# A change to a kernel

A Trainium2 kernel in raw Bass for eight cores. Each change is traced through the code before it is run; then its result is given, and at the end why.

## The inputs

From the reference program:

~~~python
D_MODEL = 1024
BATCH = 1
SEQ = 512
DEPTH = 1
CHUNK = 64
EPS = 1e-6
NEG_INF = -1e30
SSD_EXPAND = 2
D_SSD = SSD_EXPAND * D_MODEL
SSD_HEAD_DIM = 64
SSD_HEADS = D_SSD // SSD_HEAD_DIM
SSD_GROUPS = 4
SSD_STATE = 128
CONV_K = 4
CONV_DIM = D_SSD + 2 * SSD_GROUPS * SSD_STATE
ATTN_HEAD_DIM = 64
ATTN_HEADS = D_MODEL // ATTN_HEAD_DIM
ATTN_KV_HEADS = 4
ROPE_DIM = ATTN_HEAD_DIM // 4
ROPE_THETA = 500000.0
IDX_HEADS = 8
IDX_DIM = 64
DSA_MAX_TOPK = 256
QBLOCK = 128
IN_SIZES = (D_SSD, CONV_DIM, SSD_HEADS,
            ATTN_HEADS * ATTN_HEAD_DIM, ATTN_KV_HEADS * ATTN_HEAD_DIM, ATTN_KV_HEADS * ATTN_HEAD_DIM,
            IDX_HEADS * IDX_DIM, IDX_DIM, IDX_HEADS,
            D_MODEL, D_MODEL)
IN_DIM = sum(IN_SIZES)
PEER_HEADS = 8
PEER_TOPK = 16
N_KEYS = 128
N_EXPERTS = N_KEYS * N_KEYS
PEER_DKEY = 128
PEER_BLOCK = 128
kernel_name = "hybrid_ssd_dsa_peer_adaln_block"
~~~

The reference program's inputs, by name, type and shape, before any split over the cores:

~~~text
x: float32 [1, 512, 1024]
c: float32 [1, 1024]
positions: int32 [1, 512]
w_ada: float32 [1, 1024, 6144]
b_ada: float32 [1, 6144]
g_norm1: float32 [1, 1024]
g_norm2: float32 [1, 1024]
w_in: float32 [1, 1024, 9320]
conv_w: float32 [1, 4, 3072]
conv_b: float32 [1, 3072]
dt_bias: float32 [1, 32]
a_log: float32 [1, 32]
d_skip: float32 [1, 32]
g_ssd: float32 [1, 2048]
q_norm_g: float32 [1, 64]
k_norm_g: float32 [1, 64]
w_ssd_br: float32 [1, 2048, 1024]
w_attn_br: float32 [1, 1024, 1024]
w_out: float32 [1, 1024, 1024]
w_peer_q: float32 [1, 1024, 1024]
peer_subkeys: float32 [1, 8, 2, 128, 64]
peer_u: float32 [1, 16384, 1024]
peer_v: float32 [1, 16384, 1024]
~~~

## The kernel

This version passes the check below. Parts that the changes do not touch are left out, as marked.

~~~python
from contextlib import ExitStack
from itertools import islice
import numpy as np
import concourse.bass as bass
from concourse import mybir
P = 128
CORES = 8
T, D = 512, 1024
OWN = T // CORES
OWN0 = T - OWN
NT, NK = T // P, D // P
EPS = 1e-6
# ... lines 13 to 20 left out
HH = AH // 2
# ... lines 22 to 25 left out
PH, PK, NKEYS = 8, 16, 128
QH = PH // 2
# ... lines 28 to 30 left out
CW = 512
# ... lines 32 to 51 left out
def unit_names():
# ... lines 53 to 63 left out
    u += [("out", 4 * n + j) for n, j in OUT_UNITS] + [("pq", j) for j in range(8)]
# ... lines 65 to 80 left out
class Steps:
# ... lines 82 to 87 left out
    def wait(self, behind=0):
        if self.n > behind:
            self.eng.wait_ge(self.sem, self.n - behind)
def build(nc, A):
# ... lines 92 to 95 left out
    def at(name, shape, kb, dt=F):
        return nc.alloc_sbuf_tensor_at(name, shape, dt, offset=BASE + int(kb * KB))
# ... lines 98 to 106 left out
    ident, ones, tri, after = const("ident", [P, P]), const("ones", [P, P]), const("tri", [P, P]), const("after", [P, P])
    fold = const("fold", [P, P])
# ... lines 109 to 126 left out
    sm = const("sm", [P, 96])
# ... lines 128 to 133 left out
    xdec = at("xdec", [P, NT, CW], 85)
    btok = at("btok", [P, NT, SSD_G, SSD_N], 101)
    bT = at("bT", [P, SSD_G, T], 109)
    cacc, xsl = at("cacc", [P, 2, T], 93), at("xsl", [P, 2, T], 97)
    yT = at("yT", [P, NY, OWN], 125)
    rows1 = at("rows1", [P, 2, CW], 129)
    gt1, sh2 = rows1[:, 0], rows1[:, 1]
    whi = at("whi", [P, 2, UW], 117, R)
    wlo = [at("wlo0", [P, UW], 137, R), at("wlo1", [P, UW], 145, R)]
    ada = at("ada", [P, UW], 133)
    st = at("st", [P, CW], 141)
    mT = at("mT", [P, SSD_H, OWN], 149)
    kk = at("kk", [P, NT, KVH + 1, DH], 157)
    qq = at("qq", [P, HH + IH // 2, DH], 162)
    vt = at("vt", [P, NT, KVH * DH], 165)
    kT = at("kT", [P, 2, T], 169)
    kiT = at("kiT", [P, T], 175)
    qT = at("qT", [P, HH // 2, P], 173)
    qiT = at("qiT", [P, 2, P], 177)
    mb = at("mb", [P, T], 180)
    y = at("y", [P, D_SSD // 2], 182)
    z = at("z", [P, D_SSD // 2], 186)
    rr = at("rr", [P, SSD_H, OWN], 182)
    gs, ga = at("gs", [P, CW], 190), at("ga", [P, CW], 192)
    attn = at("attn", [P, HH * DH], 194)
    ctok = at("ctok", [P, CW], 192)
    cacC = at("cacC", [P, SSD_G, OWN], 190)
    adz = at("adz", [P, 2 * NT - 1, SSD_H], 143)
    cC = at("cC", [P, SSD_G, OWN], 206)
    cbm = at("cbm", [P, SSD_G, OWN], 192)
    hsq = at("hsq", [P, NT * KVH + HH, DH], 196)
    rot = at("rot", [P, 4, 32, ROT], 202)
    spl = at("spl", [P, 4, P], 141)
    rl = at("rl", [P, 4, T], 149)
    sco, work = at("sco", [P, T], 196), at("work", [P, T], 198)
    selm, eqm, cum = at("selm", [P, T], 200), at("eqm", [P, T], 202), at("cum", [P, T], 204)
    pm, pexp, pts = at("pm", [P, 2, T], 196), at("pexp", [P, 2, T], 200), at("pts", [P, 2, NT, P], 109)
    ytmp, ysq = at("ytmp", [P, CW], 204), at("ysq", [P, CW], 204)
    rows2 = at("rows2", [P, 4, CW], 157)
    sc2, gt2, g2, xh = (rows2[:, i] for i in range(4))
    attnT = at("attnT", [P, 4, P], 194)
    side = [at("side1", [P, UW], 175), side0, at("side2", [P, UW], 113)]
# ... lines 176 to 181 stand in the diff
    h2 = at("h2", [P, D], 186)
    cand, eqa = at("cand", [P, PK, PK], 190), at("eqa", [P, PK, PK], 191)
    v8, i8 = at("v8", [P, QH, 2, PK], 193), at("i8", [P, QH, 2, PK], 193.5, U32)
    if8 = at("if8", [P, QH, 2, PK], 197.5)
    sv, ci = at("sv", [P, QH, PK], 194.25), at("ci", [P, QH, PK], 194.5, U32)
    cab, cabf = at("cab", [P, 2, 8], 194.75, U32), at("cabf", [P, 2, 8], 195)
    sel, idxf = at("sel", [P, 2, 8], 195.25), at("idxf", [P, SLOTS], 195.5)
    idx = at("idx", [P, SLOTS], 196, U32)
    gsm = at("gsm", [P, QH, 4], 196.25)
    gex, dots, gel, coef = (at(n, [P, SLOTS], 196.5 + 0.25 * i) for i, n in enumerate(("gex", "dots", "gel", "coef")))
    place = at("place", [P, 8, OWN], 198)
    outh = at("outh", [P, CW], 200)
    row_kb = [4 * i for i in range(8)] + [85 + 4 * i for i in range(11)] + [32 + 4 * i for i in range(RING)]
    rows = [at(f"row{i}", [P, D], kb) for i, kb in enumerate(row_kb)]
    NB, OVER_RING = len(row_kb), len(row_kb) - RING
    ctx = ExitStack()
    with ctx:
        bank = [ctx.enter_context(nc.psum_tensor(f"bank{i}", [P, 512], F)) for i in range(8)]
        def sem(name):
            return ctx.enter_context(nc.semaphore(name))
        unit_in = [sem(f"unit_in{i}") for i in range(RING)]
        row_in = [sem(f"row_in{i}") for i in range(NB)]
        c_in, x_in, subk_in = sem("c_in"), [sem(f"x_in{i}") for i in range(NK // 2)], sem("subk_in")
        first_in, small_in = sem("first_in"), sem("small_in")
        unit_used, ada_used = sem("unit_used"), sem("ada_used")
        act_step, dve_step, pool_step = sem("act_step"), sem("dve_step"), sem("pool_step")
        consts_made, cond_done, mod_mm, mod_out = sem("consts_made"), sem("cond_done"), sem("mod_mm"), sem("mod_out")
        ada_out, x_scaled = sem("ada_out"), sem("x_scaled")
        kv_hi, kv_lo = sem("kv_hi"), sem("kv_lo")
        late_in, row_mm, row_out, row_added = sem("late_in"), sem("row_mm"), sem("row_out"), sem("row_added")
        row_scaled, h_hi = sem("row_scaled"), sem("h_hi")
        h_lo, w_hi, w_lo = sem("h_lo"), sem("w_hi"), sem("w_lo")
        sq_done, sq_pair, ssq_done, mean_done = sem("sq_done"), sem("sq_pair"), sem("ssq_done"), sem("mean_done")
        root_done, h_ready = sem("root_done"), sem("h_ready")
        kv_done, kv_out, small_done, small_out = sem("kv_done"), sem("kv_out"), sem("small_done"), sem("small_out")
        qi_done, qi_out, q_done, q_out = sem("qi_done"), sem("qi_out"), sem("q_done"), sem("q_out")
        rope_arg, rope_done, k_ready, q_ready = sem("rope_arg"), sem("rope_done"), sem("k_ready"), sem("q_ready")
        sp_dve, sp_act, ad_done = sem("sp_dve"), sem("sp_act"), sem("ad_done")
        c_done, c_first, c_conv, c_ready = sem("c_done"), sem("c_first"), sem("c_conv"), sem("c_ready")
        tile_done, tile_first, conv_done, silu_done = sem("tile_done"), sem("tile_first"), sem("conv_done"), sem("silu_done")
        suf_done, suf_exp, seg_done, seg_exp = sem("suf_done"), sem("suf_exp"), sem("seg_done"), sem("seg_exp")
        cb_done, m_done, w_done = sem("cb_done"), sem("m_done"), sem("w_done")
# ... lines 224 to 231 left out
        brs_done, bra_done, mg_done, quarters_done = sem("brs_done"), sem("bra_done"), sem("mg_done"), sem("quarters_done")
        quarters_out = sem("quarters_out")
        o_done, x1_done, x1_sq, ss2_done = sem("o_done"), sem("x1_done"), sem("x1_sq"), sem("ss2_done")
        h2_done, h2f_done, h2_out = sem("h2_done"), sem("h2f_done"), sem("h2_out")
        pq_done, pq_out, pqt_done, pqt_out = sem("pq_done"), sem("pq_out"), sem("pqt_done"), sem("pqt_out")
        sc_done, sc_out = sem("sc_done"), sem("sc_out")
        idx_ready, side_in, gexp_done, dot_done = sem("idx_ready"), sem("side_in"), sem("gexp_done"), sem("dot_done")
# ... lines 239 to 259 left out
        def lo_hi(t, h):
            return t[64 * h:64 * h + 64]
        @block.sync
        def _(sp):
# ... lines 264 to 294 left out
            for i in range(early, len(UNITS)):
# ... lines 296 to 307 left out
                if UNITS[i] == ("pq", 0):
                    sp.wait_ge(y_out, SSD_G)
                    sp.dma_start(subk[:], A["subkeys"].rearrange("p (h n) -> p h n", n=NKEYS)).then_inc(subk_in, 16)
# ... lines 311 to 315 left out
        def _(pool):
            step = Steps(pool, pool_step)
            for t, v in ((eps, EPS), (ident, 0.0), (ones, 1.0), (tri, 1.0), (after, 1.0), (fold, 0.0)):
                step(pool.memset(t[:], v))
            step(pool.iota(iota16[:], [[1, PK]], base=0, channel_multiplier=0, allow_small_or_imprecise_dtypes=True))
            step.wait()
# ... lines 322 to 327 left out
            for off in (0, 64, -64):
                step.wait()
                step(pool.affine_select(out=fold[:], in_=fold[:], compare_op=ALU.not_equal, fill=1.0, base=off,
                                        pattern=[[-1, P]], channel_multiplier=1))
            step.wait()
            pool.sem_inc(consts_made, 1)
# ... lines 334 to 353 left out
            for n, (table, s) in enumerate(GATHERS):
                if table == "U" and s % 8 == 0:
                    pool.wait_ge(idx_ready, s // 8 + 1)
                if n == OVER_RING:
                    pool.wait_ge(pq_done, QH)
# ... lines 359 to 368 left out
        def _(act):
# ... lines 370 to 377 left out
            step(act.activation(sm[:, 95:96], eps[:], ACT.Sqrt))
            act.wait_ge(ssq_done, 1)
            act.activation(rms[:, 0], bank[7][:], ACT.Sqrt, scale=1.0 / D, bias=eps[:]).then_inc(root_done, 1)
            def high_part(u):
# ... lines 382 to 389 left out
                act.activation(whi[:, m % 2], unit(u), ACT.Copy).then_inc(w_hi, 1)
            tile_unit = list(SPLIT)
            def kv_high(j):
# ... lines 393 to 395 left out
                act.activation(whi[:, j % 2], unit(("kv", j)), ACT.Copy).then_inc(kv_hi, 1)
            for n in range(NK // 2):
                act.wait_ge(ada_used, 4 * n + 4)
                act.activation(acc[:, n % 2], bank[5 + n % 2][:, 0:AC // 2], ACT.Copy).then_inc(ada_out, 1)
                if n == 0:
                    kv_high(0)
                else:
                    act.wait_ge(mod_out, n + 1)
                    for k in (2 * n, 2 * n + 1):
                        act.activation(xT[:, k], xT[:, k], ACT.Copy, scale=a1[:, k:k + 1]).then_inc(x_scaled, 1)
                for k in (2 * n, 2 * n + 1):
                    act.wait_ge(h_ready, k + 1)
                    act.activation(hTh[:, k], xT[:, k], ACT.Copy).then_inc(h_hi, 1)
                if n + 1 < NK // 2:
                    kv_high(n + 1)
            act.activation(h_last[:], xT[:, :, T - P:], ACT.Copy).then_inc(h_hi, 1)
            high_part(tile_unit[0])
            for t in range(NT):
                act.wait_ge(kv_done, NK // 2 + t)
                act.activation(kk[:, t, 0:KVH].rearrange("p h d -> p (h d)"), bank[t][:, 0:256], ACT.Copy).then_inc(kv_out, 1)
                act.activation(vt[:, t], bank[t][:, 256:512], ACT.Copy).then_inc(kv_out, 1)
# ... lines 417 to 421 left out
            act.activation(sm[:, 32:48], sm[:, 0:16], ACT.Sqrt).then_inc(root_done, 1)
            sm4 = bank[4][:, 0:NT * 96].rearrange("p (t c) -> p t c", t=NT)
            act.wait_ge(small_done, 1)
            act.activation(kk[:, :, KVH], sm4[:, :, SSD_H:96], ACT.Copy).then_inc(small_out, 1)
            act.activation(dt[:], sm4[:, :, 0:SSD_H], ACT.Copy).then_inc(small_out, 1)
            act.wait_ge(qi_done, 1)
            act.activation(qq[:, HH:].rearrange("p h d -> p (h d)"), bank[5][:, 0:256], ACT.Copy).then_inc(qi_out, 1)
            act.activation(wi[:], bank[5][:, 256:260], ACT.Copy, scale=float(IH ** -0.5)).then_inc(qi_out, 1)
# ... lines 430 to 450 left out
            def tp_evac(n):
                act.wait_ge(tp_done, n + 1)
                w = 256 if n == 4 else 512
                act.activation(tp_dst[n], bank[TP_BANK[n]][:, 0:w], ACT.Copy).then_inc(tp_out, 1)
# ... lines 455 to 459 left out
            act.activation(qq[:, 0:HH].rearrange("p h d -> p (h d)"), bank[6][:], ACT.Copy).then_inc(q_out, 1)
            act.wait_ge(mean_done, 2)
            act.activation(sm[:, 48:56], sm[:, 16:24], ACT.Sqrt).then_inc(root_done, 1)
            first_tap(1)
            act.wait_ge(c_done, 1)
            act.activation(ctok[:], bank[3][:], ACT.Copy).then_inc(c_first, 1)
# ... lines 466 to 485 left out
            for h in range(2):
                act.activation(lo_hi(eacs, h), lo_hi(bank[3], h)[:, 96 + 16 * h:112 + 16 * h], ACT.Exp).then_inc(suf_exp, 1)
            silu(3)
            def scaled_row(j):
                if j % NK:
                    wait_unit(act, ("row", j))
                    act.activation(unit(("row", j)), unit(("row", j)), ACT.Copy, scale=cT[:, j % NK:j % NK + 1]).then_inc(row_scaled, 1)
# ... lines 493 to 498 left out
            def state_copy(g):
# ... lines 500 to 502 left out
                act.activation(st[:], bank[5][:], ACT.Copy).then_inc(st_out, 1)
            def y_square(g):
# ... lines 505 to 508 left out
                act.activation(ysq[p0], y[p0, CW * (g % 2):CW * (g % 2) + CW], ACT.Square,
                               accum_out=sm[p0, 64 + g:65 + g]).then_inc(ysq_done, 1)
            def y_sqrt(g):
                p0 = slice(64 * (g // 2), 64 * (g // 2) + 64)
                act.wait_ge(ysq_done, g + 1)
                act.activation(sm[p0, 72 + g:73 + g], sm[p0, 64 + g:65 + g], ACT.Sqrt, scale=1.0 / CW, bias=eps[p0]).then_inc(root_done, 1)
            def y_transposed(g):
                act.wait_ge(yt_done, g + 1)
                act.activation(yT[:, 4 * g:4 * g + 4].rearrange("p j t -> p (j t)"), bank[6][:, 0:256], ACT.Copy).then_inc(yt_out, 1)
            def own_product(i):
                dst = (z[:, 0:CW], z[:, CW:], gs[:], ga[:])[i]
                act.wait_ge(own_done, i + 1)
                act.activation(dst, bank[3][:], ACT.Silu if i < 2 else ACT.Sigmoid).then_inc(own_out, 1)
            for t in range(NY):
                a = t - ATTN0
                if 0 <= a < HH:
                    act.wait_ge(negmax, a + 1)
                    if a >= 2:
                        act.wait_ge(pt_done, a - 1)
                    act.activation(pexp[:, a % 2], pm[:, a % 2], ACT.Exp, bias=sm[:, 16 + a:17 + a],
                                   accum_out=sm[:, 24 + a:25 + a]).then_inc(exp_done, 1)
                if a == HH + 1:
                    act.wait_ge(quarters_done, 1)
                    act.activation(attnT[:].rearrange("p j c -> p (j c)"), bank[4][:], ACT.Copy).then_inc(quarters_out, 1)
                if t and t % 4 == 0:
                    own_product(t // 4 - 1)
                if t >= 6 and t % 4 == 2:
                    y_square((t - 6) // 4)
                first_tap(4 + t)
                if t == 1:
                    for n in range(5, 9):
                        tp_evac(n)
                if 0 <= a < HH:
                    act.wait_ge(pt_done, a + 1)
                    if a >= 2:
                        act.wait_ge(pv_done, a - 1)
                    act.activation(pts[:, a % 2].rearrange("p t c -> p (t c)"), bank[4][:], ACT.Copy).then_inc(pt_out, 1)
                if t >= 5 and t % 4 == 1:
                    state_copy((t - 5) // 4)
                silu(4 + t)
                for j in range(2 * t + 2, min(2 * t + 4, 4 * NK)):
                    scaled_row(j)
                if t >= 6 and t % 4 == 2:
                    y_sqrt((t - 6) // 4)
                if t >= 7 and t % 4 == 3:
                    y_transposed((t - 7) // 4)
            own_product(3)
            state_copy(3)
            y_square(3)
            y_sqrt(3)
            y_transposed(3)
            for i in range(2):
# ... lines 561 to 582 stand in the diff
                    act.wait_ge(h2f_done, 1)
                    for h in range(2):
                        act.activation(h2[:, CW * h:CW * h + CW], bank[h][:], ACT.Copy).then_inc(h2_out, 1)
            def best_exp(j):
                act.wait_ge(idx_ready, 2 * j + 2)
                act.activation(gex[:, PK * j:PK * j + PK], sv[:, j], ACT.Exp, bias=gsm[:, j, 0:1],
                               accum_out=gsm[:, j, 1:2]).then_inc(gexp_done, 1)
            def gelu(j):
                act.wait_ge(dot_done, PK * j + PK)
                act.activation(gel[:, PK * j:PK * j + PK], dots[:, PK * j:PK * j + PK], ACT.Gelu).then_inc(gelu_done, 1)
            def places(j):
                act.wait_ge(coef_done, j + 1)
                for s in range(PK * j, PK * j + PK):
                    if s >= 8:
                        act.wait_ge(row_used, s - 7)
                    act.activation(place[:, s % 8], fold[:, 0:OWN], ACT.Copy, scale=coef[:, s:s + 1]).then_inc(placed, 1)
            best_exp(0)
            best_exp(1)
            for j in range(QH):
                gelu(j)
                if j + 2 < QH:
                    best_exp(j + 2)
                places(j)
        @block.vector
        def _(dve):
            step = Steps(dve, dve_step)
            def do(ins):
                step(ins)
                step.wait()
            def normalise(k):
                step(dve.tensor_tensor(xT[:, k], xT[:, k], rms[:, 1], ALU.mult))
            def kv_low(j):
                dve.wait_ge(kv_hi, j + 1)
                dve.tensor_tensor(wlo[j % 2][:], unit(("kv", j)), whi[:, j % 2].bitcast(F), ALU.subtract).then_inc(kv_lo, 1)
            def h_tiles(n):
                ks = slice(2 * n, 2 * n + 2)
                tp = bank[5 + n % 2][:, AC // 2:].rearrange("p (i f k c) -> p f k i c", i=2, f=2, k=2)[:, :, :, :, 0]
                dve.wait_ge(mod_mm, n + 1)
                do(dve.tensor_tensor(part[:], tp[:, 0], bada[:, ks], ALU.add))
                do(dve.tensor_tensor(mod[:, ks], tp[:, 1], part[:], ALU.add))
                do(dve.scalar_tensor_tensor(a1[:, ks], mod[:, ks, 1], 1.0, g1[:, ks], ALU.add, ALU.mult))
                dve.sem_inc(mod_out, 1)
                def shifted(k):
# ... lines 626 to 661 left out
            step.wait()
# ... lines 663 to 673 left out
            dve.sem_inc(rope_arg, 2)
            NKH = NT * KVH
            def head_norm(blocks, c0, n, gain):
# ... lines 677 to 679 left out
                step.wait()
                do(dve.tensor_reduce(sm[:, c0:c0 + n], hsq[:, c0:c0 + n], AX.X, ALU.add))
                do(dve.tensor_scalar(sm[:, c0:c0 + n], sm[:, c0:c0 + n], 1.0 / DH, EPS, ALU.mult, ALU.add))
                dve.sem_inc(mean_done, 1)
                dve.wait_ge(root_done, 2 if c0 == 0 else 3)
                do(dve.reciprocal(sm[:, c0:c0 + n], sm[:, 32 + c0:32 + c0 + n]))
                for x3, c in blocks:
                    m = x3.shape[1]
                    step(dve.tensor_tensor(x3, x3, sm[:, c:c + m].unsqueeze(2).to_broadcast([P, m, DH]), ALU.mult))
                step.wait()
                for x3, c in blocks:
                    step(dve.tensor_tensor(x3, x3, gain[:].unsqueeze(1).to_broadcast([P, x3.shape[1], DH]), ALU.mult))
                step.wait()
            def rope(blocks):
# ... lines 694 to 699 left out
                step.wait()
# ... lines 701 to 704 left out
                step.wait()
# ... lines 706 to 710 left out
            dve.sem_inc(k_ready, 1)
# ... lines 712 to 719 left out
            dve.sem_inc(sp_dve, 1)
# ... lines 721 to 731 left out
            dve.sem_inc(ad_done, 1)
# ... lines 733 to 744 left out
            def index_scores():
# ... lines 746 to 752 left out
                dve.sem_inc(ixs_done, 1)
            def index_mask():
                dve.wait_ge(fold_done, 1)
                do(dve.tensor_tensor(sco[:], bank[6][:], mask[:], ALU.mult))
                dve.sem_inc(ixm_done, 1)
# ... lines 758 to 761 left out
            def top_rounds(a, b):
                for r in range(a, b):
                    o = slice(8 * r, 8 * r + 8)
                    if r == 0:
                        for h in range(2):
                            c = slice(h * T // 2, h * T // 2 + T // 2)
                            step(dve.max(lo_hi(best, h)[:, o], lo_hi(sco, h)[:, c]))
                        step.wait()
                        for h in range(2):
                            c = slice(h * T // 2, h * T // 2 + T // 2)
                            step(dve.match_replace(lo_hi(keys, h), lo_hi(best, h)[:, o], lo_hi(sco, h)[:, c], -3e38))
                        step.wait()
# ... lines 774 to 777 left out
            def threshold():
                for h in range(2):
                    step(dve.tensor_copy(lo_hi(other, h), lo_hi(best, 1 - h)[:, ::-1]))
                step.wait()
                do(dve.tensor_tensor(other[:, 1:], best[:, 0:TOPK - 1], other[:, 1:], ALU.min))
                do(dve.tensor_reduce(sm[:, 7:8], work[:, T // 2 + TOPK - 1:], AX.X, ALU.max))
            def select():
                do(dve.tensor_scalar(selm[:], sco[:], sm[:, 7:8], 0.0, ALU.is_gt, ALU.add, accum_out=sm[:, 8:9]))
                do(dve.tensor_scalar(eqm[:], sco[:], sm[:, 7:8], None, ALU.is_equal))
                do(dve.tensor_tensor_scan(cum[:], eqm[:], eqm[:], 0.0, ALU.add, ALU.max))
                do(dve.tensor_scalar(sm[:, 9:10], sm[:, 8:9], -1.0, float(TOPK), ALU.mult, ALU.add))
            def select_rest():
                do(dve.scalar_tensor_tensor(cum[:], cum[:], sm[:, 9:10], eqm[:], ALU.is_le, ALU.mult))
# ... lines 791 to 802 left out
            dve.sem_inc(q_ready, 1)
# ... lines 804 to 824 left out
            step.wait()
            dve.sem_inc(w_done, 1)
# ... lines 827 to 834 left out
            def state_in(n):
# ... lines 836 to 849 left out
                step.wait()
                dve.sem_inc(xt_out, 1)
            def group(g):
                p0 = slice(64 * (g // 2), 64 * (g // 2) + 64)
                return p0, slice(CW * (g % 2), CW * (g % 2) + CW), [sm[p0, c + g:c + g + 1] for c in (64, 68, 72, 76)]
            def y_in(g):
# ... lines 856 to 862 left out
                dve.sem_inc(y_out, 1)
# ... lines 864 to 871 left out
            def attention_out():
                dve.wait_ge(exp_done, HH)
                do(dve.reciprocal(sm[:, 32:40], sm[:, 24:32]))
                dve.wait_ge(pv_done, HH)
                dve.tensor_tensor(attn[:].rearrange("p (e j d) -> p e j d", e=2, j=4), bank[7][:].rearrange("p (e j d) -> p e j d", e=2, j=4),
                                  sm[:, 32:40].rearrange("p (j e) -> p e j", e=2).unsqueeze(3).to_broadcast([P, 2, 4, DH]),
                                  ALU.mult).then_inc(attn_done, 1)
            for t in range(NY):
                a = t - ATTN0
                if 0 <= a < HH:
                    dve.wait_ge(s_done, a + 1)
                    if a >= 2:
                        dve.wait_ge(exp_done, a - 1)
                    do(dve.tensor_tensor_reduce(out=pm[:, a % 2], in0=bank[4][:], in1=mb[:], scale=DH ** -0.5, scalar=-3e38,
                                                op0=ALU.add, op1=ALU.max, accum_out=sm[:, 8 + a:9 + a]))
                    dve.tensor_scalar(sm[:, 16 + a:17 + a], sm[:, 8 + a:9 + a], -1.0, None, ALU.mult).then_inc(negmax, 1)
                if a == HH:
                    attention_out()
                if t >= 6 and t % 4 == 2:
                    y_in((t - 6) // 4)
                if t >= 7 and t % 4 == 3:
                    y_norm((t - 7) // 4)
                if t == 0:
                    own_pairs()
                if t - 1 in ROW_TILES:
                    dve.wait_ge(late_in, 16 * N_LATE)
                    n = ROW_TILES.index(t - 1)
                    mod_row((gt1, sh2, sc2)[n], 6, n + 1)
                conv(4 + t)
                if t:
                    state_in(t - 1)
                if t < 3:
                    top_rounds(*(FIRST_ROUNDS + (TOPK // 8 - FIRST_ROUNDS) * n // 3 for n in (t, t + 1)))
                if t == 3:
                    threshold()
                    select()
                if t == 4:
                    select_rest()
            state_in(15)
            y_in(3)
            y_norm(3)
            dve.wait_ge(own_out, 4)
            dve.wait_ge(bra_done, 1)
            do(dve.tensor_tensor(mgt[:], bank[0][:], ga[:], ALU.mult))
            for i, c in enumerate((slice(0, 256), slice(256, CW))):
                dve.wait_ge(brs_done, i + 1)
                do(dve.tensor_tensor(mg[:, c], bank[1 + i][:, 0:256], gs[:, c], ALU.mult))
                dve.tensor_tensor(mg[:, c], mg[:, c], mgt[:, c], ALU.add).then_inc(mg_done, 1)
            mod_row(gt2, 7, 4)
            dve.wait_ge(row_out, 3)
            do(dve.scalar_tensor_tensor(sc2[:], sc2[:], 1.0, g2[:], ALU.add, ALU.mult))
            for i in range(2):
                c = slice(256 * i, 256 * i + 256)
                dve.wait_ge(*((o_done, 1) if i else (unit_used, PE_ORDER["out", 3] + 1)))
# ... lines 926 to 942 stand in the diff
                c = cand[:].rearrange("p a b -> p (a b)")[:, 0:n * n]
                do(dve.tensor_tensor(c.rearrange("p (a b) -> p a b", a=n), v8[:, j, 0, 0:n].unsqueeze(2).to_broadcast([P, n, n]),
                                     v8[:, j, 1, 0:n].unsqueeze(1).to_broadcast([P, n, n]), ALU.add))
                return c
            def pick(j, b, row, n, bits):
                o = slice(8 * b, 8 * b + 8)
                do(dve.max(sv[:, j, o], row))
                do(dve.max_index(ci[:, j, o], sv[:, j, o], row))
                step(dve.tensor_scalar(cab[:, 0], ci[:, j, o], bits, None, ALU.logical_shift_right))
                do(dve.tensor_scalar(cab[:, 1], ci[:, j, o], n - 1, None, ALU.bitwise_and))
                do(dve.tensor_copy(cabf[:], cab[:]))
                q = eqa[:].rearrange("p a b -> p (a b)")[:, 0:PK * n]
                q3 = q.rearrange("p (a b) -> p a b", a=PK)
                q4 = q.rearrange("p (e k j) -> p e k j", e=2, k=8)
                do(dve.tensor_tensor(q3, cabf[:].rearrange("p e k -> p (e k)").unsqueeze(2).to_broadcast([P, PK, n]),
                                     iota16[:, 0:n].unsqueeze(1).to_broadcast([P, PK, n]), ALU.is_equal))
                do(dve.tensor_tensor(q4, q4, if8[:, j, :, 0:n].unsqueeze(2).to_broadcast([P, 2, 8, n]), ALU.mult))
                do(dve.tensor_reduce(sel[:].rearrange("p e k -> p (e k)"), q3, AX.X, ALU.add))
                c = slice(PK * j + 8 * b, PK * j + 8 * b + 8)
# ... lines 962 to 971 stand in the diff
                step.wait()
                best_of(j, 1)
                row = sums(j, PK)
                do(dve.match_replace(row, sv[:, j, 0:8], row, -3e38))
                pick(j, 1, row, PK, 4)
            def choose(j):
                choose_first(j)
                choose_rest(j)
            def products(j):
                if j == 0:
                    dve.wait_ge(h2_out, 2)
                for s in range(PK * j, PK * j + PK):
                    n = GATHER_AT["U", s]
                    dve.wait_ge(row_in[n % NB], 16 * (n // NB + 1))
                    r = rows[n % NB][:]
                    dve.tensor_tensor_reduce(out=r, in0=r, in1=h2[:], scale=1.0, scalar=0.0, op0=ALU.mult, op1=ALU.add,
                                             accum_out=dots[:, s:s + 1]).then_inc(dot_done, 1)
            def weights(j):
                c = slice(PK * j, PK * j + PK)
                dve.wait_ge(gexp_done, j + 1)
                do(dve.reciprocal(gsm[:, j, 2:3], gsm[:, j, 1:2]))
                dve.wait_ge(gelu_done, j + 1)
                dve.scalar_tensor_tensor(coef[:, c], gel[:, c], gsm[:, j, 2:3], gex[:, c], ALU.mult, ALU.mult).then_inc(coef_done, 1)
            choose(0)
            choose(1)
            products(0)
            choose(2)
            weights(0)
            products(1)
            choose(3)
            weights(1)
            products(2)
            weights(2)
            products(3)
            weights(3)
            dve.wait_ge(row_used, SLOTS)
            do(dve.tensor_tensor(outh[:], bank[2][:], gt2[:], ALU.mult))
            dve.tensor_tensor(outh[:], outh[:], x1[:], ALU.add).then_inc(out_made, 1)
        @block.tensor
        def _(pe):
            pe.wait_ge(consts_made, 1)
            for k in range(0, NK, 2):
# ... lines 1014 to 1016 left out
            def mod_row(r, b):
                pe.wait_ge(row_added, NK * (r + 1))
                for h in range(2):
                    ins = pe.matmul(lo_hi(bank[b], h), ones[:, 0:64], ada[:, CW * h:CW * h + CW], start=True, stop=True)
# ... lines 1021 to 1023 left out
            def pair(name, j, units, lhs, b, width=CW):
# ... lines 1025 to 1027 left out
                for a in range(n):
                    k = n * (j % units) + a
                    for h in range(2):
                        ins = pe.matmul(lo_hi(b, h)[:, 0:width], lhs(k), w[:, a, h], start=(k == 0), stop=(k == n * units - 1))
# ... lines 1032 to 1094 left out
            for h in range(2):
                for k in range(NK):
                    ins = pe.matmul(lo_hi(bank[5], h)[:, 256:260], own(k), w_small[:, k, 96 + 4 * h:100 + 4 * h],
# ... lines 1098 to 1110 left out
            def prep_t(n):
                o = bank[TP_BANK[n]]
                if n == 2:
                    for t in range(NT):
                        for e in range(2):
                            ins = pe.matmul(lo_hi(o, e)[:, t * P:(t + 1) * P], kk[:, t, KVH], ident[:], start=True, stop=True)
                elif n < 5:
                    for i in range((4, 4, 0, 4, 2)[n]):
                        src = kk[:, i, 2 * n:2 * n + 2] if n < 2 else qq[:, 2 * i:2 * i + 2] if n == 3 else qq[:, HH + 2 * i:HH + 2 * i + 2]
                        ins = pe.transpose(o[:, i * P:(i + 1) * P], src.rearrange("p h d -> p (h d)"), ident[:])
# ... lines 1121 to 1153 left out
            for n in range(4):
                e = slice(64 * (n % 2), 64 * (n % 2) + 64)
                for h in range(2):
                    ins = pe.matmul(lo_hi(bank[2 + n], h), qiT[e, n // 2, 64 * h:64 * h + 64], kiT[e], start=True, stop=True)
# ... lines 1158 to 1162 left out
            pe.matmul(bank[6][:], fold[:], sco[:], start=True, stop=True).then_inc(fold_done, 1)
# ... lines 1164 to 1167 left out
            for h in range(2):
                ins = pe.matmul(lo_hi(bank[3], h)[:, 0:P], tri[64:128, 64:128], ad[64:128].rearrange("p t h -> p (t h)"),
# ... lines 1170 to 1195 left out
            def y_mm(g):
# ... lines 1197 to 1201 left out
                o5, o6 = lo_hi(bank[5], g // 2), lo_hi(bank[6], g // 2)
# ... lines 1203 to 1207 left out
            def y_t(g):
                p0 = slice(64 * (g // 2), 64 * (g // 2) + 64)
                pe.wait_ge(yn_done, g + 1)
                for f in range(4):
                    c = CW * (g % 2) + P * f
                    ins = pe.transpose(bank[6][:, OWN * f:OWN * f + OWN], y[p0, c:c + P], ident[p0, p0])
                ins.then_inc(yt_done, 1)
            def scores(n):
# ... lines 1216 to 1220 left out
                for h in range(2):
                    ins = pe.matmul(lo_hi(bank[4], h), qT[e, n // 2, 64 * h:64 * h + 64], kT[e, h], start=True, stop=True)
# ... lines 1223 to 1228 left out
            def values(n):
                pe.wait_ge(pt_out, n + 1)
                e, j = n % 2, n // 2
                for h in range(2):
                    o = lo_hi(bank[7], h)[:, (4 * e + j) * DH:(4 * e + j + 1) * DH]
# ... lines 1234 to 1238 left out
            def quarters(o, src, js=range(4)):
                for j in js:
                    ins = pe.transpose(o[:, j * P:(j + 1) * P], src[:, j * P:(j + 1) * P], ident[:])
                ins.then_inc(quarters_done, 1)
            def by_quarter(x):
                return lambda k: x[:, k % 4, 64 * (k // 4):64 * (k // 4) + 64]
            for t in range(NY):
# ... lines 1246 to 1277 left out
                if 0 <= a < HH:
                    values(a)
                if t >= 5 and t % 4 == 1:
                    y_mm(g)
                if a == HH:
                    pe.wait_ge(attn_done, 1)
                    quarters(bank[4], attn)
            pe.wait_ge(quarters_out, 1)
            pe.wait_ge(conv_done, 19)
            for j in range(4):
                pair("br_a", j, 8, by_quarter(attnT), bank[0])
            x_t(15)
            for j in range(4, 8):
                pair("br_a", j, 8, by_quarter(attnT), bank[0])
            state(3)
            def br_s(j, parts):
                wait_unit(pe, ("br_s", j))
                w = unit(("br_s", j)).rearrange("p (h c) -> p h c", h=2)
                for i in parts:
                    for h in range(2):
                        ins = pe.matmul(lo_hi(bank[1 + i], h)[:, 0:256], yT[:, j], w[:, h, 256 * i:256 * i + 256], start=(j == 0), stop=(j == 15))
                if 1 in parts:
                    free("br_s", j, ins)
                return ins
            pe.wait_ge(yt_out, 3)
            pe.wait_ge(conv_done, 20)
            for j in range(3):
                br_s(j, (0, 1))
            y_mm(3)
            for j in range(3, 10):
                br_s(j, (0, 1))
            y_t(3)
            for j in range(10, 12):
                br_s(j, (0, 1))
            pe.wait_ge(yt_out, 4)
            for j in range(12, 16):
                ins = br_s(j, (0,))
            ins.then_inc(brs_done, 1)
            for j in range(12, 16):
                br_s(j, (1,))
            pe.wait_ge(own_out, 4)
            pe.wait_ge(mg_done, 1)
            quarters(bank[5], mg, (0, 1))
# ... lines 1321 to 1340 stand in the diff
                pe.wait_ge(pq_out, j + 1)
                pe.transpose(bank[4 + j % 2][:, 0:P], pq[:, j * P:(j + 1) * P], ident[:]).then_inc(pqt_done, 1)
            def key_scores(j):
                pe.wait_ge(pqt_out, j + 1)
                if j:
                    pe.wait_ge(sc_out, 2 * j)
                for e in range(2):
                    k = slice(64 * e, 64 * e + 64)
                    for h in range(2):
                        ins = pe.matmul(lo_hi(bank[6 + e], h)[:, 0:NKEYS], pqT[k, j, 64 * h:64 * h + 64], subk[k, QH * h + j],
# ... lines 1351 to 1368 stand in the diff
                        p0 = slice(64 * h, 64 * h + 64)
                        ins = pe.matmul(bank[h][:], fold[p0], h2h[p0], start=True, stop=True)
# ... lines 1371 to 1377 stand in the diff
                pe.wait_ge(row_in[n % NB], 16 * (n // NB + 1))
                for h in range(2):
                    ins = pe.matmul(lo_hi(bank[2], h), place[:, s % 8], rows[n % NB][:, CW * h:CW * h + CW],
                                    start=(s == 0), stop=(s == SLOTS - 1))
                ins.then_inc(row_used, 1)
def lay_out(inp):
    a = {k: np.asarray(v) for k, v in inp.items()}
    col = lambda v: np.ascontiguousarray(v.reshape(-1, P).T)
    w_in = a["w_in"][0]
    def block(w):
        return [w[256 * j:256 * j + 256].reshape(2, P, CW).transpose(1, 0, 2).reshape(P, UW) for j in range(NK // 2)]
    def tiles(w):
        return [w[:, P * j:P * j + P].reshape(NK, P, P).transpose(1, 0, 2).reshape(P, UW) for j in range(4)]
    def pair(lo, hi):
        width = lo.shape[1]
        n = UW // (2 * width)
        w = np.stack([lo, hi], axis=1)
        return [w[n * P * j:n * P * (j + 1)].reshape(n, P, 2, width).transpose(1, 0, 2, 3).reshape(P, UW)
                for j in range(w.shape[0] // (n * P))]
    def halves(w):
        n = w.shape[1] // 2
        return pair(w[:, :n], w[:, n:])
    order = [4 * e + j for j in range(4) for e in range(2)]
    wq = w_in[:, C_Q:C_Q + AH * DH].reshape(D, 2, HH, DH)[:, :, order].reshape(D, AH * DH)
    cols = lambda c, n=CW: w_in[:, c:c + n]
    parts = {"kv": block(cols(C_K)), "qi": halves(cols(C_QI)), "q": halves(wq), "c": block(cols(C_C)), "b": tiles(cols(C_B)),
             "gs": halves(cols(C_G, D)), "ga": halves(cols(C_G + D, D)), "br_s": halves(a["w_ssd_br"][0]),
             "br_a": halves(a["w_attn_br"][0]), "out": [u for i in range(2) for u in pair(*(a["w_out"][0][:, c + 256 * i:c + 256 * i + 256] for c in (0, CW)))]}
    heads = a["w_peer_q"][0].reshape(2, 2, 2, P, 2, QH, P).transpose(5, 1, 3, 0, 2, 4, 6)
    parts["pq"] = [heads[j, i].reshape(P, UW) for j in range(QH) for i in range(2)]
    for b in range(SSD_G):
        parts[f"xs{b}"] = tiles(cols(C_XS + CW * b))
    for i in range(2):
        parts[f"z{i}"] = pair(cols(C_Z + CW * i), cols(C_Z + D + CW * i))
    w_ada = a["w_ada"][0]
    first = w_ada[:, :THIRD].reshape(4, 2, P, 2, NK // 2, 2, P).transpose(4, 0, 2, 1, 5, 3, 6)
    parts["ada0"] = [first[n, i].reshape(P, UW) for n in range(NK // 2) for i in range(4)]
    parts["row"] = [w_ada[P * k:P * k + P, THIRD + UW * i:THIRD + UW * i + UW] for i in range(4) for k in range(NK)]
    small = np.concatenate([cols(C_DT, SSD_H), cols(C_KI, DH), cols(C_WI, IH)], axis=1)
    by_half = lambda v: np.repeat(v.reshape(2, -1), OWN, axis=0)
    b_rows = a["b_ada"][0, THIRD:].reshape(4, D)
    wide = lambda v: np.broadcast_to(v.reshape(1, -1), (P, v.size))
    packed = {
# ... lines 1421 to 1423 left out
    shared = {
# ... lines 1425 to 1427 left out
        "subkeys": a["peer_subkeys"][0].transpose(1, 3, 0, 2).reshape(P, PH * NKEYS),
# ... lines 1429 to 1433 left out
    for c in range(CORES):
# ... lines 1435 to 1437 left out
        at = np.zeros(T, pos.dtype)
# ... lines 1439 to 1442 left out
        half = x[n - OWN:n].reshape(OWN, 2, CW).transpose(1, 0, 2).reshape(P, CW)
# ... lines 1444 to 1448 left out
def kernel(**inputs):
# ... lines 1450 to 1454 left out
    aps["out"] = nc.dram_tensor("out", (P, CW), mybir.dt.float32, kind="ExternalOutput").ap()
    build(nc, aps)
    r = run_bass_kernel_spmd(nc, maps, core_ids=list(range(CORES)))
    outs = [r.results[c]["out"].reshape(2, OWN, CW).transpose(1, 0, 2).reshape(OWN, D) for c in range(CORES)]
    return np.ascontiguousarray(np.concatenate(outs))[None]
~~~

## The check

Each version is built for the chip and then run in the instruction-level simulator with its race detector on. The run must end, and the outputs must be finite and agree with the reference within bounds. A version can fail by a data race, a semaphore race, a deadlock, NaN or inf, wrong values, a read of memory that it has not written, or a refusal by the build. The simulator fills memory that was never written with NaN and refuses most reads of bytes that still belong to an earlier tile.

## Change 1, to the kernel above

~~~diff
--- before.py
+++ after.py
@@ -176,6 +176,7 @@
     mg, mgt, mgT = at("mg", [P, CW], 173), at("mgt", [P, CW], 175), at("mgT", [P, 4, P], 178)
     x1, h2h, h2T = at("x1", [P, CW], 165), at("h2h", [P, CW], 167), at("h2T", [P, 4, P], 169)
     x1sq = at("x1sq", [P, CW], 171)
+    gh, gT, sh2T = at("gh", [P, CW], 180), at("gT", [P, 4, P], 190), at("sh2T", [P, 4, P], 192)
     subk = at("subk", [P, PH, NKEYS], 149)
     pq, pqT = at("pq", [P, CW], 171), at("pqT", [P, QH, P], 173)
     sc = at("sc", [P, QH, 2, NKEYS], 182)
@@ -561,22 +562,31 @@
                 act.wait_ge(quarters_done, 2 + i)
                 act.activation(mgT[:, 2 * i:2 * i + 2].rearrange("p j c -> p (j c)"), bank[(5, 3)[i]][:, 256 * i:256 * i + 256],
                                ACT.Copy).then_inc(quarters_out, 1)
+            act.wait_ge(quarters_done, 4)
+            act.activation(sh2T[:].rearrange("p j c -> p (j c)"), bank[1][:], ACT.Copy).then_inc(quarters_out, 1)
             for i in range(2):
                 act.wait_ge(x1_done, i + 1)
                 act.activation(x1sq[:, 256 * i:256 * i + 256], x1[:, 256 * i:256 * i + 256], ACT.Square,
                                accum_out=sm[:, 80 + i:81 + i]).then_inc(x1_sq, 1)
+                act.wait_ge(quarters_done, 5 + i)
+                act.activation(gT[:, 2 * i:2 * i + 2].rearrange("p j c -> p (j c)"), bank[(5, 7)[i]][:, 256 * i:256 * i + 256],
+                               ACT.Copy).then_inc(quarters_out, 1)
             act.wait_ge(ss2_done, 1)
             act.activation(sm[:, 82:83], bank[3][:, 0:1], ACT.Sqrt, scale=1.0 / D, bias=eps[:]).then_inc(root_done, 1)
-            for i in range(2):
-                act.wait_ge(quarters_done, 4 + i)
-                act.activation(h2T[:, 2 * i:2 * i + 2].rearrange("p j c -> p (j c)"), bank[(5, 7)[i]][:, 256 * i:256 * i + 256],
-                               ACT.Copy).then_inc(quarters_out, 1)
             for j in range(QH):
-                act.wait_ge(pq_done, j + 1)
-                act.activation(pq[:, j * P:(j + 1) * P], bank[j][:, 0:P], ACT.Copy).then_inc(pq_out, 1)
+                if j:
+                    act.wait_ge(pq_done, j + 1)
+                    act.activation(pq[:, j * P:(j + 1) * P], bank[j][:, 0:P], ACT.Copy).then_inc(pq_out, 1)
                 act.wait_ge(pqt_done, j + 1)
                 act.activation(pqT[:, j], bank[4 + j % 2][:, 0:P], ACT.Copy).then_inc(pqt_out, 1)
+                if j == 0:
+                    for i in range(2):
+                        act.wait_ge(quarters_done, 7 + i)
+                        act.activation(h2T[:, 2 * i:2 * i + 2].rearrange("p j c -> p (j c)"), bank[(1, 3)[i]][:, 256 * i:256 * i + 256],
+                                       ACT.Copy).then_inc(quarters_out, 1)
                 act.wait_ge(sc_done, j + 1)
+                if j == 0:
+                    act.wait_ge(h2_done, 5)
                 act.activation(sc[:, j, 0], bank[6][:, 0:NKEYS], ACT.Copy).then_inc(sc_out, 1)
                 act.activation(sc[:, j, 1], bank[7][:, 0:NKEYS], ACT.Copy).then_inc(sc_out, 1)
                 if j == 1:
@@ -926,17 +936,22 @@
                 do(dve.tensor_tensor(x1[:, c], bank[(6, 4)[i]][:, 0:256], gt1[:, c], ALU.mult))
                 do(dve.tensor_tensor(x1[:, c], x1[:, c], xh[:, c], ALU.add))
                 dve.sem_inc(x1_done, 1)
-            do(dve.tensor_tensor(h2h[:], x1[:], sc2[:], ALU.mult))
+                do(dve.tensor_tensor(gh[:, c], x1[:, c], sc2[:, c], ALU.mult))
+                dve.sem_inc(h2_done, 1)
             dve.wait_ge(root_done, 8)
             do(dve.reciprocal(sm[:, 83:84], sm[:, 82:83]))
             for c in (slice(0, 256), slice(256, CW)):
-                dve.scalar_tensor_tensor(h2h[:, c], h2h[:, c], sm[:, 83:84], sh2[:, c], ALU.mult, ALU.add).then_inc(h2_done, 1)
+                dve.scalar_tensor_tensor(h2h[:, c], gh[:, c], sm[:, 83:84], sh2[:, c], ALU.mult, ALU.add).then_inc(h2_done, 1)
+            dve.wait_ge(pq_done, 1)
+            do(dve.tensor_copy(pq[:, 0:P], bank[2][:, 0:P]))
+            dve.scalar_tensor_tensor(pq[:, 0:P], bank[0][:, 0:P], sm[:, 83:84], pq[:, 0:P], ALU.mult, ALU.add).then_inc(pq_out, 1)
             def best_of(j, b):
+                src = [bank[6 + e][:, 0:NKEYS] for e in range(2)] if j == b == 0 else [sc[:, j, e] for e in range(2)]
                 for e in range(2):
-                    step(dve.max(v8[:, j, e, 8 * b:8 * b + 8], sc[:, j, e]))
+                    step(dve.max(v8[:, j, e, 8 * b:8 * b + 8], src[e]))
                 step.wait()
                 for e in range(2):
-                    step(dve.max_index(i8[:, j, e, 8 * b:8 * b + 8], v8[:, j, e, 8 * b:8 * b + 8], sc[:, j, e]))
+                    step(dve.max_index(i8[:, j, e, 8 * b:8 * b + 8], v8[:, j, e, 8 * b:8 * b + 8], src[e]))
                 step.wait()
                 step(dve.tensor_copy(if8[:, j, :, 8 * b:8 * b + 8], i8[:, j, :, 8 * b:8 * b + 8]))
             def sums(j, n):
@@ -962,10 +977,18 @@
                 do(dve.scalar_tensor_tensor(idxf[:, c], sel[:, 0], float(NKEYS), sel[:, 1], ALU.mult, ALU.add))
                 dve.tensor_copy(idx[:, c], idxf[:, c]).then_inc(idx_ready, 1)
             def choose_first(j):
-                dve.wait_ge(sc_out, 2 * j + 2)
+                if j:
+                    dve.wait_ge(sc_out, 2 * j + 2)
+                else:
+                    dve.wait_ge(sc_done, 1)
                 best_of(j, 0)
+                if j == 0:
+                    step.wait()
+                    dve.sem_inc(h2_done, 1)
                 pick(j, 0, sums(j, 8), 8, 3)
             def choose_rest(j):
+                if j == 0:
+                    dve.wait_ge(sc_out, 2)
                 for e in range(2):
                     step(dve.match_replace(sc[:, j, e], v8[:, j, e, 0:8], sc[:, j, e], -3e38))
                 step(dve.tensor_scalar(gsm[:, j, 0:1], sv[:, j, 0:1], -1.0, None, ALU.mult))
@@ -1321,20 +1344,22 @@
             mod_row(3, 7)
             pe.wait_ge(mg_done, 2)
             quarters(bank[3], mg, (2, 3))
+            quarters(bank[1], sh2)
             for n, j in OUT_UNITS:
                 if n == 0:
                     pe.wait_ge(quarters_out, 2 if j == 0 else 3)
                 pair("out", 4 * n + j, 4, by_quarter(mgT), bank[(6, 4)[n]], 256)
-            pe.wait_ge(x1_sq, 2)
-            pe.matmul(bank[3][:, 0:1], fold[:], sm[:, 80:81], start=True, stop=False)
-            pe.matmul(bank[3][:, 0:1], fold[:], sm[:, 81:82], start=False, stop=True).then_inc(ss2_done, 1)
-            def query(j, i):
+            def query(j, i, src, o):
                 wait_unit(pe, ("pq", 2 * j + i))
                 w = unit(("pq", 2 * j + i)).rearrange("p (k h c) -> p k h c", k=4, h=2)
                 for a in range(4):
                     k = 4 * (a // 2) + 2 * i + a % 2
                     for h in range(2):
-                        ins = pe.matmul(lo_hi(bank[j], h)[:, 0:P], by_quarter(h2T)(k), w[:, a, h], start=(k == 0), stop=(k == NK - 1))
+                        ins = pe.matmul(lo_hi(o, h)[:, 0:P], by_quarter(src)(k), w[:, a, h], start=(k == 0), stop=(k == NK - 1))
+                return ins
+            def head_query(j, i):
+                pe.wait_ge(quarters_out, 7 + i)
+                ins = query(j, i, h2T, bank[j])
                 if i:
                     ins.then_inc(pq_done, 1)
             def query_t(j):
@@ -1351,18 +1376,30 @@
                                         start=True, stop=True)
                 ins.then_inc(sc_done, 1)
             pe.wait_ge(row_out, 4)
+            pe.wait_ge(h2_done, 1)
+            quarters(bank[5], gh, (0, 1))
+            pe.wait_ge(quarters_out, 4)
             for i in range(2):
-                pe.wait_ge(h2_done, i + 1)
-                quarters(bank[(5, 7)[i]], h2h, (2 * i, 2 * i + 1))
+                query(0, i, sh2T, bank[2])
+            pe.wait_ge(h2_done, 2)
+            quarters(bank[7], gh, (2, 3))
+            pe.wait_ge(x1_sq, 2)
+            pe.matmul(bank[3][:, 0:1], fold[:], sm[:, 80:81], start=True, stop=False)
+            pe.matmul(bank[3][:, 0:1], fold[:], sm[:, 81:82], start=False, stop=True).then_inc(ss2_done, 1)
+            for i in range(2):
+                pe.wait_ge(quarters_out, 5 + i)
+                ins = query(0, i, gT, bank[0])
+            ins.then_inc(pq_done, 1)
+            pe.wait_ge(subk_in, 16)
             pe.wait_ge(root_done, 8)
-            pe.wait_ge(subk_in, 16)
-            for i in range(2):
-                pe.wait_ge(quarters_out, 4 + i)
-                query(0, i)
             for j in range(QH):
                 query_t(j)
+                if j == 0:
+                    for i in range(2):
+                        pe.wait_ge(h2_done, 3 + i)
+                        quarters(bank[(1, 3)[i]], h2h, (2 * i, 2 * i + 1))
                 if 0 < j < QH - 1:
-                    query(j + 1, 0)
+                    head_query(j + 1, 0)
                 key_scores(j)
                 if j == 1:
                     for h in range(2):
@@ -1371,7 +1408,7 @@
                     ins.then_inc(h2f_done, 1)
                 if j < QH - 1:
                     for i in range(j > 0, 2):
-                        query(j + 1, i)
+                        head_query(j + 1, i)
             for s in range(SLOTS):
                 n = GATHER_AT["V", s]
                 pe.wait_ge(placed, s + 1)
~~~

### Trace

**Step 1: the hunks.**
- Allocation: `gh` at 180 KB, `gT` at 190, `sh2T` at 192, each `[P,512]` fp32 (2 KB).
- ACT: copies bank 1 to `sh2T`, copies banks 5/7 to `gT` between the squares, skips `pq[0]`, moves the `h2T` copies to j=0 from banks 1/3, and adds a wait for `h2_done` 5.
- DVE tail: forms `gh` per half, takes `h2h` from `gh`, and builds `pq[:,0:P]` from banks 2 and 0.
- DVE choice: `best_of(0,0)` reads banks 6/7, followed by a fifth `h2_done`. `choose_rest(0)` waits for `sc_out` 2.
- PE: transposes `sh2` into bank 1, runs query 0 twice (banks 2 and 0), moves the norm matmuls and the `h2h` transposes, and adds `head_query` with `quarters_out` 7+i.

**Step 2: space.** `gh` covers 180 to 182, between `mgT` (178 to 180) and `sc` (182 to 186). The earlier printed owner is `mb`, read by the DVE in the attention loop. The DVE writes `gh` much later in the same queue, behind the `do` waits that cover those reads.
`gT` covers 190 to 192, over `gs` and later `cand`/`eqa`. `sh2T` covers 192 to 194, over `ga` and later `v8` (193) and `i8` (193.5). Does ACT overwrite `gs` or `ga` too early? ACT waits for `quarters_done` 4. PE issues that transpose after `pe.wait_ge(mg_done, 2)`, and the second `mg_done` follows the DVE's last read of both gates.
Does the DVE write `v8` while PE still reads `sh2T`? The first `v8` write follows `sc_done` 1, raised by a matmul behind all of query 0. The Trainium skill (TensorE page) says MATMULs start and complete in program order. That closes it. `cand` over `gT` closes by the same increment.
Some allocations (`side0` among them) are left out and cannot be checked against 180 KB.

**Step 3: `quarters_done` and `quarters_out`.** PE raises `quarters_done`: attn 1, mg 2 and 3, sh2 4, gh 5 and 6, h2h 7 and 8. ACT waits for 1, then 2, 3, then 4, then 5+i, then 7+i. `quarters_out` is attnT 1, mgT 2 and 3, sh2T 4, gT 5 and 6, h2T 7 and 8. PE waits 2/3 for `out`, 4 before `sh2T`, 5+i before `gT`, and 7+i in `head_query`. Every number names the right copy, and one engine raises each semaphore.

**Step 4: is `sh2` written before PE transposes it?** Its writer is the DVE's `mod_row` for n=1 in the t loop; the body is left out. PE has waited for `mg_done` 2, from an instruction far behind it in the DVE's strict FIFO queue, with many completed `do` waits between. The old consumer was on the DVE; the new one on PE is covered by that later increment.

**Step 5: PSUM banks before query 0.**
- Bank 1: `br_s` part 0 is read before `mg_done` 1; then come the `sh2` transposes.
- Bank 5, columns 0:256: mg is copied by `quarters_out` 2. PE passed 3 before writing gh there.
- Bank 7: the `mod_row(3, 7)` result is drained at `row_out` 4, awaited before gh(2,3).
- Bank 2: the `br_s` part 1 read precedes `mg_done` 2.
- Bank 0: the `br_a` read precedes `mg_done` 1.
- Bank 3: mgT i=1 is read at `quarters_out` 3, and the norm matmuls follow.

While ACT reads bank 5 for `gT`, PE writes bank 2 or 7. While ACT reads bank 7, PE writes bank 3 or 0. No pair shares a bank.

**Step 6: do ACT and PE wait on each other around the norm?** ACT raises `x1_sq` 1, waits for `quarters_done` 5, copies, waits for `x1_done` 2, raises `x1_sq` 2, then waits for `quarters_done` 6. PE issues quarters 5 after `h2_done` 1, queries `sh2T` after `quarters_out` 4 (ACT's copy before the squares), and issues quarters 6 after `h2_done` 2. Only then does it wait for `x1_sq` 2. The DVE reaches `h2_done` 2 with no ACT wait in the x1 loop. No cycle.

**Step 7: the value of query 0.** Bank 0 holds (x1·sc2)W and bank 2 holds sh2·W. The DVE forms bank0 · `sm[:,83:84]` + pq. `fold` sums both halves, so partitions t and 64+t carry the same root for token t, and the query output keeps the token at 64h+t. The scale factors out of the product over D, so this equals h2·W up to rounding.
Accumulation order: i=0 gives k=0,1,4,5 and i=1 gives k=2,3,6,7, so `start` comes first and `stop` last. The two h outputs lie in different quadrants, so their clears do not meet.
Each DVE instruction has one PSUM tensor input (bank 2, then bank 0), and the `do` completes the copy before it is reread.

**Step 8: `pq` memory and weight units.** `pq` lies on `x1sq` at 171. PE waited for `x1_sq` 2 before `pq_done` 1, so ACT's squares have landed. Units `("pq",0)` and `("pq",1)` are read twice. Can the slot be reloaded between? `pq` closes the unit list, `query` frees nothing, and the gather over the ring waits for `pq_done` 4. The body of `wait_unit` is left out; the second call asks for the same unit.

**Step 9: `pq_out` has two raisers.** The DVE gives 1, ACT gives 2 to 4. Could ACT's first one satisfy `pq_out` 1? ACT stands at `pqt_done` 1, raised by `query_t(0)`, which waits for `pq_out` 1. Thus the DVE's is first.

**Step 10: j=0 and j=1.** `query_t(0)` writes bank 4, whose x1 read precedes `h2_done` 2. PE then waits for `h2_done` 3 and 4. The counts are gh 1, 2, h2h 3, 4, best 5. It transposes `h2h` into bank 1 (`sh2T` copied at 4) and bank 3 (the Sqrt read closed by `root_done` 8). ACT copies `pqT`, then h2T. `key_scores(0)` writes banks 6/7: bank 6 was read before `h2_done` 1, bank 7 by the gT copy at `quarters_out` 6. `head_query(1,0)` rewrites bank 1 after 7; `query(3)` rewrites bank 3 after 8.
At j=1, `fold` products overwrite banks 0 and 1: `pq_out` 1 and 2 cover both readers.

**Step 11: DVE and ACT both read banks 6/7.** Reads against reads can collide, by the Trainium skill's PSUM page. The DVE's `best_of(0,0)` follows `sc_done` 1, then `step.wait()` and `dve.sem_inc(h2_done, 1)`. ACT holds at `act.wait_ge(h2_done, 5)` before its bank 6 read. The reads are serial. PE's `key_scores(1)` needs `sc_out` 2, after ACT. The DVE needs no ACT result during `best_of(0,0)`, so no deadlock arises. `choose_rest(0)` waits for `sc_out` 2 before `match_replace` on `sc`. `max` and `max_index` have one fp32 PSUM stream plus SBUF values; the skill's remark on paired match instructions allows it.

**Step 12: does `h2_done` 5 mix with 3 and 4?** All come from the DVE. The final one follows a wait on later DVE work, and ACT has already passed `quarters_done` 8, which implies PE saw 4. The order is fixed.

**Step 13: weighing.** No fault was found. The riskiest new access is the DVE read of banks 6/7 beside ACT's, closed by the wait for `h2_done` 5. The next is `sh2T` over `ga` and `v8`, closed by `mg_done` 2 and `sc_done` 1. Residual risk lies in the omitted allocations and helpers and in rounding near expert ties. The forecast is that this version passes.

Verdict before the run: it passes the check (chance of passing: 87 in 100).

### Result

The version passed the check. It also gave the right result on a Trainium2 chip.

## Why change 1 passed

A near version failed with a data race:

~~~text
PsumBankConflict: PSUM bank conflict (core 0): Activation READ(bank6) and the earlier DVE READ(bank6) both use PSUM bank 6, partitions 0-31, and nothing orders them: the earlier instruction is DVE instruction #424 and engine Activation is only synchronized with DVE instructions through #423.
Prior Instruction I-2660 : DVE Max wait:S[sc_done]>=1 out=[dt.float32@v8_150_set:[[128, 128], [1, 8]]] in=[dt.float32@bank6_set:[[512, 128], [1, 128]]]  update:S[dve_step]++1
Current Instruction I-1673 : ACT Activation wait:S[sc_done]>=1 out=[dt.float32@sc_146_set:[[1024, 128], [1, 128]]] in=[dt.float32@bank6_set:[[512, 128], [1, 128]], 0, 1, 0] func=ActivationFunctionType.Copy  update:S[sc_out]++1
~~~

From that version to this one:

~~~diff
--- before.py
+++ after.py
@@ -586,4 +586,6 @@
                                        ACT.Copy).then_inc(quarters_out, 1)
                 act.wait_ge(sc_done, j + 1)
+                if j == 0:
+                    act.wait_ge(h2_done, 5)
                 act.activation(sc[:, j, 0], bank[6][:, 0:NKEYS], ACT.Copy).then_inc(sc_out, 1)
                 act.activation(sc[:, j, 1], bank[7][:, 0:NKEYS], ACT.Copy).then_inc(sc_out, 1)
@@ -981,4 +983,7 @@
                     dve.wait_ge(sc_done, 1)
                 best_of(j, 0)
+                if j == 0:
+                    step.wait()
+                    dve.sem_inc(h2_done, 1)
                 pick(j, 0, sums(j, 8), 8, 3)
             def choose_rest(j):
@@ -1365,6 +1370,4 @@
                 if j:
                     pe.wait_ge(sc_out, 2 * j)
-                if j == 1:
-                    pe.wait_ge(idx_ready, 1)
                 for e in range(2):
                     k = slice(64 * e, 64 * e + 64)
~~~

The easiest place to break is `best_of(0, 0)`: it now reads `bank[6 + e]` straight from PSUM, while ACT copies the same banks into `sc`. Both start from `sc_done` 1. The Trainium skill's PSUM page says two engines on one bank and quadrant collide, reads against reads included.

Here the DVE runs `step.wait()` and then `dve.sem_inc(h2_done, 1)`, the fifth count. ACT holds at `act.wait_ge(h2_done, 5)` before its copy of bank 6. It copies bank 7 later in the same queue.

The near version lacked the DVE's wait and fifth count, and ACT's wait for it. Its message names DVE Max I-2660 and Activation I-1673, each waiting on `sc_done`, reading bank 6, partitions 0-31. That version did make PE wait for `idx_ready` 1 before `key_scores(1)`, which held back PE's rewrite but not ACT. The PE wait could go: `sc_out` 2 now follows ACT's copies, which follow the DVE's reads.

There is no cycle. The DVE needs no ACT result between `sc_done` 1 and `h2_done` 5, and it waits for `sc_out` 2 only in `choose_rest(0)`.

The split query is exact algebra: bank 0 times the per-token reciprocal root, plus bank 2. The chip run separately gave the right result.

The trace in hindsight. Step 11 decided it: it took the ACT and DVE reads of banks 6 and 7 as a possible collision and closed it with `act.wait_ge(h2_done, 5)`, the line the near version lacked. The counts recount correctly: `quarters_done` to 8, `quarters_out` to 8, `h2_done` to 5, `pq_out` 1 from the DVE and 2 to 4 from ACT. Steps 2, 4 and 8 rested partly on left-out allocations, the body of `mod_row` and `wait_unit`. The passing check settles these doubts for the simulator, along with rounding near expert ties on its inputs; the chip result is separate evidence.

To carry over. When a change makes a second engine read a PSUM bank directly beside an existing reader, check for a wait that orders the two reads themselves; a shared wait on the producer, or a wait placed only on the next writer, does not.
